# A change to a kernel

A Trainium2 kernel in raw Bass. Each change is traced through the code before it is run; then its result is given, and at the end why.

## The inputs

From the reference program:

~~~python
D_MODEL = 1024
BATCH = 1
SEQ = 512
DEPTH = 1
GRID_W = 64
NA_HEADS = 8
NA_HEAD_DIM = 64
NA_WIDTH = NA_HEADS * NA_HEAD_DIM
NA_WIN_ROWS = 8
NA_WIN_COLS = 16
DIFF_HEADS = 4
DIFF_HEAD_DIM = 64
DIFF_V_DIM = 2 * DIFF_HEAD_DIM
DIFF_QK = DIFF_HEADS * 2 * DIFF_HEAD_DIM
DIFF_WIDTH = DIFF_HEADS * DIFF_V_DIM
MIX_WIDTH = NA_WIDTH + DIFF_WIDTH
IN_WIDTH = 3 * NA_WIDTH + 2 * DIFF_QK + DIFF_WIDTH
IN_SPLITS = (NA_WIDTH, 2 * NA_WIDTH, 3 * NA_WIDTH, 3 * NA_WIDTH + DIFF_QK, 3 * NA_WIDTH + 2 * DIFF_QK)
ATTN_BLOCK = 128
T5_BUCKETS = 32
T5_MAX_DIST = 128
PEER_HEADS = 8
PEER_NKEYS = 128
PEER_N = PEER_NKEYS * PEER_NKEYS
PEER_DKEY = 256
PEER_TOPK = 16
PEER_CHUNK = 128
LN_EPS = 1e-5
DN_ALPHA = (2.0 * DEPTH) ** 0.25
DN_BETA = (8.0 * DEPTH) ** -0.25
NEG_BIG = -1e30
kernel_name = "hybrid_natten_diffattn_peer_encoder"
_drawn_inputs = setup_inputs
def setup_inputs(seed: int = 0) -> dict:
    key = jax.random.key(seed)
    ks = jax.random.split(key, 24)
    nrm = jax.random.normal
    f32 = jnp.float32
    d = D_MODEL
    return {
        "x": nrm(ks[0], (BATCH, SEQ, d), f32),
        "c": nrm(ks[1], (BATCH, d), f32),
        "w_ada": nrm(ks[2], (DEPTH, d, 6 * d), f32) * (0.2 * d ** -0.5),
        "b_ada": nrm(ks[3], (DEPTH, 6 * d), f32) * 0.01,
        "w_in": nrm(ks[4], (DEPTH, d, IN_WIDTH), f32) * d ** -0.5,
        "w_out": nrm(ks[5], (DEPTH, MIX_WIDTH, d), f32) * (MIX_WIDTH ** -0.5 * DN_BETA),
        "na_rpb": nrm(ks[6], (DEPTH, NA_HEADS, 2 * NA_WIN_ROWS - 1, 2 * NA_WIN_COLS - 1), f32) * 0.1,
        "t5_bias": nrm(ks[7], (T5_BUCKETS, DIFF_HEADS), f32) * 0.1,
        "lambda_q1": nrm(ks[8], (DEPTH, DIFF_HEAD_DIM), f32) * 0.1,
        "lambda_k1": nrm(ks[9], (DEPTH, DIFF_HEAD_DIM), f32) * 0.1,
        "lambda_q2": nrm(ks[10], (DEPTH, DIFF_HEAD_DIM), f32) * 0.1,
        "lambda_k2": nrm(ks[11], (DEPTH, DIFF_HEAD_DIM), f32) * 0.1,
        "diff_subln": 1.0 + 0.02 * nrm(ks[12], (DEPTH, DIFF_V_DIM), f32),
        "ln1_g": 1.0 + 0.02 * nrm(ks[13], (DEPTH, d), f32),
        "ln1_b": 0.02 * nrm(ks[14], (DEPTH, d), f32),
        "w_query": nrm(ks[15], (DEPTH, d, PEER_HEADS * PEER_DKEY), f32) * d ** -0.5,
        "sub_keys": nrm(ks[16], (DEPTH, 2, PEER_NKEYS, PEER_DKEY // 2), f32) * (PEER_DKEY // 2) ** -0.5,
        "expert_down": nrm(ks[17], (DEPTH, PEER_N, d), f32) * d ** -0.5,
        "expert_up": nrm(ks[18], (DEPTH, PEER_N, d), f32) * DN_BETA,
        "ln2_g": 1.0 + 0.02 * nrm(ks[19], (DEPTH, d), f32),
        "ln2_b": 0.02 * nrm(ks[20], (DEPTH, d), f32),
    }
def setup_inputs(seed=0):
    import zlib
    import numpy as np
    out = dict(_drawn_inputs(seed))
    spreads = {}
    factors = {'na_rpb': 2.71,
     'lambda_k1': 4.971,
     'lambda_q2': 5.427,
     'diff_subln': 2.797,
     'ln2_g': 2.835,
     'ln2_b': 2.949}
    for name, (base, spread) in spreads.items():
        noise = np.random.default_rng([zlib.crc32(name.encode()), seed]).standard_normal(out[name].shape)
        drawn = base * np.exp(spread * noise) if base else spread * noise
        out[name] = __import__('jax').numpy.asarray(drawn.astype(out[name].dtype))
    for name, factor in factors.items():
        out[name] = (out[name] * factor).astype(out[name].dtype)
    return out
~~~

## The kernel

This version passes the check below. Parts that the changes do not touch are left out, as marked.

~~~python
import math
from contextlib import ExitStack
import numpy as np
import concourse.bass as bass
from concourse import mybir
F32 = mybir.dt.float32
U32 = mybir.dt.uint32
ALU = mybir.AluOpType
ACT = mybir.ActivationFunctionType
AX_X = mybir.AxisListType.X
P = 128
D = 1024
SEQ = 512
TILES = SEQ // P
KB = D // P
HALF = 512
GRID_W = 64
GRID_H = SEQ // GRID_W
NA_HEADS, DH = 8, 64
WIN_ROWS, WIN_COLS = 8, 16
RPB_R, RPB_C = 2 * WIN_ROWS - 1, 2 * WIN_COLS - 1
DIFF_HEADS = 4
T5_BUCKETS, T5_MAX_DIST = 32, 128
PEER_HEADS, NKEYS, TOPK = 8, 128, 16
LN_EPS = 1e-5
ALPHA = 2.0 ** 0.25
# ... lines 27 to 33 stand in the diff
SETS = HEADS * TOPK
ADA_CHUNKS, IN_CHUNKS = 12, 6
ADA_FIRST = 4
IN_ORDER = [2, 5, 3, 4, 0, 1]
ADA_ON_DVE = [KB, KB, 5, 5]
STREAM = [("ada", i) for i in range(ADA_FIRST)]
for _i in range(IN_CHUNKS):
    STREAM += [("proj", IN_ORDER[_i])] + [("ada", i) for i in range(ADA_FIRST + 2 * _i, min(ADA_FIRST + 2 * _i + 2, ADA_CHUNKS))]
CHUNKS = len(STREAM)
# ... lines 43 to 60 stand in the diff
        if n == 0:
            g += [("t5_line", (s,)) for s in range(2)]
            g += [("keys_t", ())]
    for a in range(len(ATT) + 3):
        if a < len(ATT):
# ... lines 66 to 91 left out
    for c, t, first in QUERY_AT:
# ... lines 93 to 96 left out
    if slot in KEYS_AT:
        return ("key_scores", KEYS_AT[slot])
    if slot in U_AT:
# ... lines 100 to 102 left out
GROUPS = FIRST_GROUPS + [group_at(i) for i in range(SETS) if group_at(i)]
INDEX = {g: i for i, g in enumerate(GROUPS)}
# ... lines 105 to 114 left out
    for at in range(SETS + UP_LAG):
# ... lines 116 to 120 left out
PLACE_OF, LAST_USE, USES = {}, {}, {}
# ... lines 122 to 141 left out
EVAC = [evacuated(g) for g in range(len(GROUPS))]
# ... lines 143 to 146 left out
def build(nc, x, c, w_ada, b_ada, w_in, w_out, na_rpb, t5_bias, lambda_q1, lambda_k1, lambda_q2,
# ... lines 148 to 150 left out
    with ctx:
        def sb(name, shape, dt=F32):
            return ctx.enter_context(nc.sbuf_tensor(name, shape, dt))
        def sem(name):
            return ctx.enter_context(nc.semaphore(name))
        x_sb = sb("x_sb", [P, TILES, D])
        region_q, region_w = 16 * HALF, WSLOTS * KB * HALF
        big = sb("big", [P, region_q + region_w + 2 * D + KB * SEQ + 4096])
        at = region_q + region_w
        ln_tmp = big[:, at:at + 2 * D].rearrange("p (a d) -> p a d", a=2)
        region_h = big[:, at + 2 * D:at + 2 * D + KB * SEQ]
        misc = big[:, at + 2 * D + KB * SEQ:at + 2 * D + KB * SEQ + 4096]
        region_qw = big[:, 0:region_q + region_w]
        region_v = sb("region_v", [P, TILES, D])
        mods = sb("mods", [P, 4, D])
        ident = sb("ident", [P, P])
        keys_t = sb("keys_t", [P, 2, NKEYS])
        subln = sb("subln", [P, P])
        expert_idx = sb("expert_idx", [P, TILES * PEER_HEADS * TOPK], U32)
        small = sb("small", [P, 64])
        stats = sb("stats", [P, 2, 6])
        cols = sb("cols", [P, 3 * KB])
# ... lines 173 to 179 stand in the diff
        pool_sum = region_h[:, ADA_FIRST * HALF:(ADA_FIRST + 2) * HALF].rearrange("p (i n) -> p i n", i=2)
# ... lines 181 to 187 stand in the diff
        keys_nat = region_qw[:, 6144:6144 + 2 * P].rearrange("p (a k) -> p a k", a=2)
        mix_t = region_qw[:, 0:2048].rearrange("p (r k s) -> p r k s", r=2, k=KB)
        diag = region_qw[:, 0:2048].rearrange("p (r m) -> p r m", r=TOPK)
        ln1_rows = region_qw[:, 2048:4096].rearrange("p (a d) -> p a d", a=2)
        u_t = region_qw[:, 4096:6144].rearrange("p (k s) -> p k s", k=KB)
        dots = region_qw[:, 6144:6656]
        gate_arg = region_qw[:, 6656:7168]
        w_flat = [big[:, region_q + i * KB * HALF:region_q + (i + 1) * KB * HALF] for i in range(WSLOTS)]
        w_slot = [w.rearrange("p (k n) -> p k n", k=KB) for w in w_flat]
        t5_bias_sb = w_flat[T5_SLOT][:, 0:DIFF_HEADS * T5_SPAN].rearrange("p (h j) -> p h j", h=DIFF_HEADS)
# ... lines 198 to 210 stand in the diff
        probs_t = misc[:, 3072:4096].rearrange("p (r k s) -> p r k s", r=2, k=4)
        key_scores = misc[:, 0:2048].rearrange("p (t h n) -> p t h n", t=2, h=4)
        query_t = misc[:, 2048:3072].rearrange("p (b s) -> p b s", b=4)
        match = misc[:, 3072:3584].rearrange("p (a k e) -> p a k e", a=2, k=TOPK)
        cand = misc[:, 3072:3328]
# ... lines 216 to 243 left out
        sums = ln_tmp[:, 0, :]
        lam_in = ln_tmp[:, 0, 0:4 * DH].rearrange("p (a d) -> p a d", a=4)
        pair = [ctx.enter_context(nc.psum_tensor(f"pair{i}", [P, D], F32)) for i in range(4)]
        bank = [pair[i // 2][:, (i % 2) * HALF:(i % 2 + 1) * HALF] for i in range(BANKS)]
        u_cur = pair[3]
        def bank_of(g):
# ... lines 250 to 257 stand in the diff
        t5_in = sem("t5_in")
        keys_in = sem("keys_in")
        norm_ready = sem("norm_ready")
        mod_summed = sem("mod_summed")
        mod_ready = sem("mod_ready")
        pool_summed = sem("pool_summed")
        t5_ready = sem("t5_ready")
        x_in = sem("x_in")
        rows_in = sem("rows_in")
        mods_in = sem("mods_in")
        w_in_slot = [sem(f"w_in_slot{i}") for i in range(WSLOTS)]
        pe_group = sem("pe_group")
        act_evac = sem("act_evac")
        dve_evac = sem("dve_evac")
        ones_set = sem("ones_set")
# ... lines 273 to 279 stand in the diff
        c_exp_done = sem("c_exp_done")
        c_ready = sem("c_ready")
        shift_ready = sem("shift_ready")
        lam_sum = sem("lam_sum")
# ... lines 284 to 309 left out
        stored = sem("stored")
        first_attention = INDEX[("scores", (0, 0))]
        block = ctx.enter_context(nc.Block())
        @block.sync
        def _(sp):
# ... lines 315 to 321 stand in the diff
            sp.dma_start(keys_nat, sub_keys[0].rearrange("a n k -> n a k")).then_inc(keys_in, 16)
            def chunk_used(n):
                kind, i = STREAM[n]
                if n < ADA_FIRST:
                    sp.wait_ge(mod_summed, 1)
                elif kind == "ada":
                    sp.wait_ge(ada_summed, i + 1)
                else:
                    sp.wait_ge(pe_group, INDEX[("proj", (n, i, 3))] + 1)
            def load_chunk(n):
                kind, i = STREAM[n]
                src = (w_ada if kind == "ada" else w_in)[0, :, i * HALF:(i + 1) * HALF]
                if n >= WSLOTS:
                    chunk_used(n - WSLOTS)
                sp.dma_start(w_slot[n % WSLOTS], src.rearrange("(k p) n -> p k n", p=P))\
                  .then_inc(w_in_slot[n % WSLOTS], 16)
            for n in range(WSLOTS):
                load_chunk(n)
# ... lines 340 to 396 stand in the diff
                             .rearrange("(k p) n -> p k n", p=P)).then_inc(w_in_slot[QUERY_SLOT[c]], 16)
            load_query(2, ("query", (0, 3, 1, 1)))
            load_query(3, ("query", (1, 3, 1, 1)))
            load_query(0, ("query", (2, 3, 0, 2)))
            load_query(1, ("query", (3, 3, 0, 2)))
            sp.wait_ge(u_ready, TILES)
            for i, v in enumerate((ln2_g, ln2_b)):
                sp.dma_start(ln2_rows[:, i, :], v[0].partition_broadcast(P)).then_inc(ln2_in, 16)
            load_query(2, ("query", (0, 3, 2, 2)))
# ... lines 406 to 413 stand in the diff
            def link(ins):
                steps[0] += 1
                ins.then_inc(pool_step, 1)
                pool.wait_ge(pool_step, steps[0])
            nc.gpsimd.memset(rpb_t, 1.0).then_inc(ones_set, 1)
# ... lines 419 to 424 left out
            def sum_blocks(n):
                pool.wait_ge(w_in_slot[n], 16)
# ... lines 427 to 446 left out
            def wait_for_place(gather):
# ... lines 448 to 450 left out
                kind, at = before
                if kind == "down":
                    pool.wait_ge(dot_done, at + 1)
                else:
                    pool.wait_ge(up_done, at + 1)
            last = len(ATT) - 1
            pool.wait_ge(dve_evac, EVAC[INDEX[("values", (last,))]][1])
            pool.wait_ge(pe_group, INDEX[("values", (last,))] + 1)
            for n, gather in enumerate(GATHERS):
                kind, at = gather
                place = PLACE_OF[gather]
                if kind == "down" and at % TOPK == 0:
                    pool.wait_ge(idx_ready, at // TOPK + 1)
                if n == FIRST_SETS:
                    pool.wait_ge(pe_group, INDEX[("out", (TILES - 1, 1))] + 1)
                wait_for_place(gather)
                nc.gpsimd.indirect_dma_start(
                    places[place], None, (expert_down if kind == "down" else expert_up)[0],
                    bass.IndirectOffsetOnAxis(expert_idx[:, at:at + 1], 0)).then_inc(place_in_use[place], 16)
        @block.tensor
        def _(pe):
            def product(ps, pairs):
                last = None
                for i, (a, b) in enumerate(pairs):
                    last = nc.tensor.matmul(ps, a, b, start=(i == 0), stop=(i == len(pairs) - 1))
                return last
# ... lines 477 to 488 left out
            def wait_for_bank(g):
                before = before_in_bank(g)
                if before is not None and GROUPS[g] != ("h_dve", (6,)):
                    on_dve, count = EVAC[before]
                    pe.wait_ge(dve_evac if on_dve else act_evac, count)
            def query_weights(c, first, n):
                loads = {(0, 0): 1, (0, 1): 1, (1, 0): 1, (1, 1): 1, (2, 0): 2, (3, 0): 2, (0, 2): 3, (1, 2): 3,
                         (2, 2): 4, (3, 2): 4}[c, first]
                slot = QUERY_SLOT[c]
                pe.wait_ge(w_in_slot[slot], 16 * (STREAM_LOADS[slot] + loads))
                for t in range(first, first + n):
                    pe.wait_ge(act_evac, EVAC[INDEX[("u_t", (t, 1))]][1])
            def query_part(ps, c, b, first, n, k):
                lo = (first % 2) * P
# ... lines 503 to 510 left out
            def key_products(ps, c, t):
                lo = (t % 2) * P
                pe.wait_ge(act_evac, EVAC[INDEX[query_of(c, t)]][1])
# ... lines 514 to 517 left out
            for g, (kind, args) in enumerate(FIRST_GROUPS):
# ... lines 519 to 523 left out
                elif kind == "rpb_cols":
                    pe.wait_ge(rpb_in, 16)
                    last = nc.tensor.transpose(ps[0:RPB_C, 0:NA_HEADS * RPB_R], rpb_nat,
                                               ident[0:NA_HEADS * RPB_R, 0:NA_HEADS * RPB_R])
                elif kind == "na_table":
                    j, = args
# ... lines 530 to 542 stand in the diff
                        last = nc.tensor.transpose(ps[:, a * P:(a + 1) * P], keys_nat[:, a, :], ident[:, :])
                elif kind == "ada":
                    _, i, _ = args
                    pe.wait_ge(ada_summed, i + 1)
                    last = product(ps[:, :], [(ones, ada_sum[:, i % 2, :])])
                elif kind in ("h_act", "h_dve"):
                    k, = args
                    if k == 0:
                        pe.wait_ge(norm_ready, TILES)
                    for t in range(TILES):
                        last = nc.tensor.transpose(ps[:, t * P:(t + 1) * P], x_norm[:, t, k * P:(k + 1) * P], ident[:, :])
                elif kind == "proj":
                    n, which, b = args
                    if g == FIRST_PROJ:
                        pe.wait_ge(act_evac, EVAC[INDEX[("h_act", (KB - 1,))]][1])
                        pe.wait_ge(dve_evac, EVAC[INDEX[("h_dve", (KB - 2,))]][1])
                    if b == 0:
                        pe.wait_ge(w_in_slot[n % WSLOTS], 16 * (n // WSLOTS + 1))
# ... lines 561 to 565 left out
                elif kind == "scores":
                    a, m = args
                    t, h = ATT[a]
                    if h < NA_HEADS:
                        part, q_at, k_at = (h % 2) * DH, h // 2, 4 + h // 2
                    else:
# ... lines 572 to 586 stand in the diff
                    a, = args
# ... lines 588 to 594 stand in the diff
                    for i in range(4):
                        k = 4 * s + i
                        last = nc.tensor.transpose(ps[:, i * P:(i + 1) * P], mixed[:, t, k * P:(k + 1) * P], ident[:, :])
                elif kind == "out":
                    t, s = args
                    pe.wait_ge(act_evac, EVAC[INDEX[("mix_t", (t, 1))]][1])
                    if t == 0:
                        pe.wait_ge(w_in_slot[OUT_SLOT[s]], 16 * (STREAM_LOADS[OUT_SLOT[s]] + 1))
# ... lines 603 to 605 left out
                elif kind == "query":
                    c, b, first, n = args
# ... lines 608 to 613 left out
                last.then_inc(pe_group, 1)
# ... lines 615 to 619 left out
            pe.wait_ge(act_evac, firsts_act)
            pe.wait_ge(dve_evac, EVACS_DVE)
            for at in range(SETS):
# ... lines 623 to 626 left out
                place = PLACE_OF["up", at]
                pe.wait_ge(diag_done, at + 1)
                pe.wait_ge(place_in_use[place], 16 * USES["up", at])
# ... lines 630 to 635 left out
                if step:
                    c, first, b, k = step
# ... lines 638 to 643 left out
                    if k == KB - 1:
                        last.then_inc(pe_group, 1)
                elif group_at(at):
# ... lines 647 to 650 left out
                    last.then_inc(pe_group, 1)
        @block.scalar
        def _(act):
            act.wait_ge(dve_evac, EVAC[INDEX[("cols", ())]][1])
            nc.scalar.activation(c_exp, c_col, ACT.Exp, scale=-1.0).then_inc(c_exp_done, 1)
            def ln_deviation(n):
                act.wait_ge(ln_var, n + 1)
                nc.scalar.activation(ln_std[:, 0:1], mean_var[:, 1:2], ACT.Sqrt, bias=eps).then_inc(ln_dev, 1)
# ... lines 659 to 667 left out
            def evacuate(g):
                kind, args = GROUPS[g]
                ps = bank_of(g)
                act.wait_ge(pe_group, g + 1)
                if kind == "u_t":
                    t, s = args
                    lo = (t % 2) * P
                    dst = u_t[:, 4 * s:4 * s + 4, lo:lo + P]
                    ps = ps.rearrange("p (k s) -> p k s", k=4)
                elif kind == "query":
                    c, b, first, n = args
                    lo = (first % 2) * P
                    dst = query_t[:, b, lo:lo + n * P]
                    ps = ps[:, 0:n * P]
                else:
                    c, t = args
                    dst = key_scores[:, t % 2, 2 * (c % 2):2 * (c % 2) + 2, :]
# ... lines 685 to 689 left out
                nc.scalar.activation(dst, ps, ACT.Copy).then_inc(act_evac, 1)
            for g, (kind, args) in enumerate(FIRST_GROUPS):
                ps = bank_of(g)
                if kind in ("u_t", "query", "key_scores"):
# ... lines 694 to 700 left out
                    if (kind, args) == ("query", (1, 0, 1, 1)):
                        expert_gelu(0)
                        gate(1)
                    evacuate(g)
# ... lines 705 to 713 stand in the diff
                    continue
# ... lines 715 to 721 stand in the diff
                                             scale=rstd4[:, t:t + 1]).then_inc(norm_ready, 1)
                act.wait_ge(pe_group, g + 1)
                if kind == "h_act":
                    k, = args
                    act.wait_ge(mod_ready, 1)
                    nc.scalar.activation(h_t[:, k, :], ps[:, :], ACT.Identity, bias=mod_cols[:, k:k + 1],
                                         scale=mod_cols[:, KB + k:KB + k + 1]).then_inc(act_evac, 1)
                    continue
# ... lines 730 to 739 stand in the diff
                    dst = keys_t[:, :, :].rearrange("p a n -> p (a n)")
                elif kind == "proj":
                    _, which, b = args
                    if (which, b) == (0, 0):
                        act.wait_ge(na_written, 16)
                    if which % 3 == 2:
# ... lines 746 to 760 stand in the diff
                    at = head * TOPK + j
                    if at >= TOPK:
                        act.wait_ge(up_done, at - TOPK + 1)
                    nc.scalar.activation(diag[:, j, :], ident[:, :], ACT.Copy,
                                         scale=weights[:, head % 2, j:j + 1]).then_inc(diag_done, 1)
                    if at >= EVAC_AFTER and group_at(at - EVAC_AFTER):
                        evacuate(INDEX[group_at(at - EVAC_AFTER)])
            def deviation(t):
                act.wait_ge(var2_ready, t + 1)
                nc.scalar.activation(rstd4[:, 0:1], mean_var[:, 1:2], ACT.Sqrt, bias=eps).then_inc(sqrt_done, 1)
            act.wait_ge(pe_group, INDEX[("out", (TILES - 1, 1))] + 1)
# ... lines 772 to 784 left out
        def _(dve):
# ... lines 786 to 796 left out
            def ln_step(t, step):
# ... lines 798 to 802 left out
                elif step in (2, 6):
                    dve.wait_ge(ln_dev, 2 * t + 1 + step // 6)
                    link(v.reciprocal(ln_std[:, 1:2], ln_std[:, 0:1]))
                    dst = x1 if step == 2 else tmp
# ... lines 807 to 810 left out
                elif step == 7:
                    v.tensor_tensor(u_sb[:, t, :], tmp, mods[:, 1, :], ALU.add).then_inc(u_ready, 1)
            def add_mix(t):
                for s in range(2):
                    g = INDEX[("out", (t, s))]
                    if (t, s) == (0, 0):
                        dve.wait_ge(dve_evac, EVAC[LAST_ADA][1])
# ... lines 818 to 820 left out
                    dve.wait_ge(pe_group, g + 1)
                    v.tensor_tensor(y, bank_of(g), mods[:, 0, s * HALF:(s + 1) * HALF], ALU.mult).then_inc(dve_evac, 1)
                    dve.wait_ge(dve_evac, EVAC[g][1])
# ... lines 824 to 839 left out
            dve.wait_ge(pe_group, g + 1)
            v.tensor_copy(cols[:, :], bank[g % BANKS][:, 0:3 * KB]).then_inc(dve_evac, 1)
            g = INDEX[("rpb_cols", ())]
            dve.wait_ge(ones_set, 1)
            dve.wait_ge(pe_group, g + 1)
# ... lines 845 to 852 stand in the diff
                link(last)
                link(v.bn_aggr(mean_var4[:, t, :], stats[:, :, :]))
            v.tensor_copy(var4, mean_var4[:, :, 1]).then_inc(var_ready, 1)
# ... lines 856 to 863 left out
            def sum_chunk(n):
                at = STREAM.index(("ada", n))
                dve.wait_ge(w_in_slot[at % WSLOTS], 16 * (at // WSLOTS + 1))
                if n >= ADA_FIRST + 2:
                    dve.wait_ge(dve_evac, EVAC[INDEX[("ada", (STREAM.index(("ada", n - 2)), n - 2, 0))]][1])
# ... lines 869 to 885 left out
            for g, (kind, args) in enumerate(GROUPS):
                ps = bank_of(g)
                if kind == "ada":
                    at, n, _ = args
                    if n < ADA_CHUNKS - 1:
                        sum_chunk(n + 1)
                    dve.wait_ge(pe_group, g + 1)
                    if n == ADA_FIRST:
                        dve.wait_ge(mods_in, 16)
                    part, s = n // 2, n % 2
                    dst = mods[:, part - 2, s * HALF:(s + 1) * HALF]
                    v.scalar_tensor_tensor(out=dst, in0=ps[:, :], scalar=0.0 if part == 3 else 1.0, in1=dst,
                                           op0=ALU.add, op1=ALU.add).then_inc(dve_evac, 1)
                elif kind == "h_dve":
                    k, = args
                    dve.wait_ge(pe_group, g + 1)
                    v.tensor_scalar(h_t[:, k, :], ps[:, :], mod_cols[:, KB + k:KB + k + 1], mod_cols[:, k:k + 1],
                                    ALU.mult, ALU.add).then_inc(dve_evac, 1)
# ... lines 904 to 912 left out
                        sum_chunk(ADA_FIRST)
                elif kind == "scores":
                    a, m = args
# ... lines 916 to 933 stand in the diff
                    v.tensor_scalar_mul(max_neg[:, slot:slot + 1], row_max[:, slot:slot + 1], -1.0)\
                     .then_inc(max_ready, 1)
                elif kind == "values":
                    a, = args
                    t, h = ATT[a]
                    dve.wait_ge(pe_group, g + 1)
                    if h < NA_HEADS:
                        slot = (a % 3) * 2
                        v.tensor_scalar(mixed[:, t, h * DH:(h + 1) * DH], ps[:, 0:DH], row_inv[:, slot:slot + 1],
                                        None, ALU.mult).then_inc(dve_evac, 1)
                    else:
                        lo = HALF + (h - NA_HEADS) * P
                        v.tensor_copy(mixed[:, t, lo:lo + P], ps[:, 0:P]).then_inc(dve_evac, 1)
                    if h == NA_HEADS + DIFF_HEADS - 1:
                        dve.wait_ge(dve_evac, EVAC[g][1])
# ... lines 949 to 961 left out
            def choose(head, step):
                t, h = HEAD_AT[head]
                h0, h1 = key_scores[:, t % 2, h % 4, 0:NKEYS], key_scores[:, t % 2, h % 4, NKEYS:2 * NKEYS]
                lo = 0 if step < 3 else 8
                top, where = top_v[:, :, lo:lo + 8], top_i[:, :, lo:lo + 8]
                if step == 0 and head % 2 == 0:
                    dve.wait_ge(act_evac, EVAC[INDEX[("key_scores", (h // 2, t))]][1])
# ... lines 969 to 1019 left out
            def residual(t):
# ... lines 1021 to 1023 left out
                for s in range(2):
                    half = slice(s * HALF, (s + 1) * HALF)
# ... lines 1026 to 1033 left out
                v.bn_aggr(mean_var, stats[:, :, :]).then_inc(var2_ready, 1)
            def finish(t):
                dve.wait_ge(sqrt_done, t + 1)
                link(v.reciprocal(rstd4[:, 1:2], rstd4[:, 0:1]))
# ... lines 1038 to 1044 stand in the diff
            for step in range(8):
                ln_step(0, step)
            add_mix(1)
            for step in range(TOPK):
# ... lines 1049 to 1052 left out
            for head in range(HEADS):
# ... lines 1054 to 1059 left out
                for j in range(TOPK):
                    at = head * TOPK + j
                    place = PLACE_OF["down", at]
                    dve.wait_ge(place_in_use[place], 16 * USES["down", at])
                    v.tensor_tensor_reduce(out=places[place], in0=places[place], in1=u_cur[:, :], scale=1.0,
                                           scalar=0.0, op0=ALU.mult, op1=ALU.add,
                                           accum_out=dots[:, at:at + 1]).then_inc(dot_done, 1)
# ... lines 1067 to 1084 left out
def finish_maps(v, dve, link, a, row_inv, row_sum, exp_done, neg_lambda, probs, diff_done):
    lo = (a % 3) * 2
# ... lines 1087 to 1089 left out
    if n == 2:
        link(v.tensor_tensor(row_inv[:, lo + 1:lo + 2], row_inv[:, lo + 1:lo + 2], neg_lambda, ALU.mult))
        link(v.tensor_scalar(probs[:, a % 3, 1, :], probs[:, a % 3, 1, :], row_inv[:, lo + 1:lo + 2], None, ALU.mult))
        v.scalar_tensor_tensor(out=probs[:, a % 3, 0, :], in0=probs[:, a % 3, 0, :], scalar=row_inv[:, lo:lo + 1],
                               in1=probs[:, a % 3, 1, :], op0=ALU.mult, op1=ALU.add).then_inc(diff_done, 1)
def na_placement():
    col = np.arange(GRID_W)
    start = np.clip(col - WIN_COLS // 2, 0, GRID_W - WIN_COLS)
    valid = (col[None] >= start[:, None]) & (col[None] < start[:, None] + WIN_COLS)
    off = np.clip(col[None] - col[:, None], -(WIN_COLS - 1), WIN_COLS - 1) + WIN_COLS - 1
    place = np.zeros((T5_BUCKETS, GRID_W, GRID_W), np.float32)
# ... lines 1101 to 1107 stand in the diff
    exact = half // 2
    n = np.abs(rel)
    far = np.maximum(n, 1).astype(np.float32)
    large = exact + (np.log(far / np.float32(exact)) / np.float32(math.log(T5_MAX_DIST / exact))
                     * np.float32(half - exact)).astype(np.int32)
# ... lines 1113 to 1117 left out
def kernel(**inputs):
# ... lines 1119 to 1124 left out
    arrays, args = {}, []
    for name, a in given.items():
        arrays[f"in_{name}"] = a
        args.append(nc.dram_tensor(f"in_{name}", a.shape, mybir.dt.from_np(a.dtype), kind="ExternalInput").ap())
    args.append(nc.dram_tensor("out_x", (1, SEQ, D), F32, kind="ExternalOutput").ap())
# ... lines 1130 to 1132 left out
~~~

## The check

Each version is built for the chip and then run in the instruction-level simulator with its race detector on. The run must end, and the outputs must be finite and agree with the reference within bounds. A version can fail by a data race, a semaphore race, a deadlock, NaN or inf, wrong values, a read of memory that it has not written, or a refusal by the build. The simulator fills memory that was never written with NaN and refuses most reads of bytes that still belong to an earlier tile. The race detector takes semaphore waits and drains, with what follows from them, as order. Queue order serves between TensorE's matmuls and transposes, except in the row-tile case below; on another engine it does not order a compute instruction's write after an earlier compute instruction's read, whatever the distance. It also counts as data races, when nothing orders them, two engines on one PSUM bank and 32-partition quadrant, reads included; two matmuls from different row tiles of one tiling mode into one bank and quadrant; and two Pool instructions in which different Q7 cores both read or both write the same 16 partitions, the cores being counted from each operand's start partition. A wait on an engine's compute instruction covers its earlier compute instructions. Most reads of SBUF or PSUM bytes last written under another tensor's name are refused, padding included.

## Change 1, to the kernel above

~~~diff
--- before.py
+++ after.py
@@ -27,7 +27,13 @@
 LAMBDA_INIT = 0.8 - 0.6 * math.exp(-0.0)
 NEG_BIG = -1e30
 REMOVED = -3.4e38
-T5_SPAN = SEQ + 3 * P
+T5_SPAN = SEQ + 3 * (P // 8)
+T5_COPIES = P // GRID_H
+COLS = P // GRID_H
+OCTET = 8 * GRID_H
+NEAR = [[0, 1, 2, 3], [2, 3, 4, 1], [4, 5, 6, 3], [4, 5, 6, 7]]
+WINDOW = 4 * OCTET
+NA_ROW = NA_HEADS * RPB_R * 8
 BANKS = 6
 WSLOTS = 5
 HEADS = TILES * PEER_HEADS
@@ -43,18 +49,25 @@
 HEAD_ORDER = [0, 1, 8, 2, 3, 9, 4, 5, 10, 6, 7, 11]
 ATT = [(t, h) for t in range(TILES) for h in HEAD_ORDER]
 STREAM_LOADS = [len(range(i, CHUNKS, WSLOTS)) for i in range(WSLOTS)]
-NA_BIAS_SLOT = [0, 1]
+NA_SLOT = 0
 T5_SLOT = 3
 OUT_SLOT = [2, 4]
-QUERY_SLOT = [0, 1, 0, 1]
+QUERY_SLOT = [1, 0, 1, 0]
 FIRST_PLACES, PLACES = 8, 16
 UP_LAG = TOPK + 3
 WEIGH_AT = 2
 def maps_of(a):
     return 1 if ATT[a][1] < NA_HEADS else 2
+NA_TABLE = [0, 1, 1, 0]
+NA_LOAD = [0, 1, 1, 2]
+def key_blocks(a):
+    return WINDOW // P if ATT[a][1] < NA_HEADS else SEQ // P
+def octet_runs(t):
+    near = NEAR[t]
+    return [(near[0], 4, 0)] if t in (0, TILES - 1) else [(near[0], 3, 0), (near[3], 1, 3)]
 def phase_a_groups():
     g = [("cols", ()), ("rpb_cols", ())]
-    g += [("na_table", (j,)) for j in range(8)]
+    g += [("na_table", (j,)) for j in range(4)]
     g += [("h_act" if k % 3 == 1 else "h_dve", (k,)) for k in range(KB)]
     for n, (kind, i) in enumerate(STREAM[ADA_FIRST:]):
         g += [(kind, (n + ADA_FIRST, i, b)) for b in range(4 if kind == "proj" else 1)]
@@ -173,7 +186,7 @@
         mod_cols = sb("mod_cols", [P, 2 * KB])
         mean_var4 = sb("mean_var4", [P, TILES, 2])
         shift4 = sb("shift4", [P, TILES])
-        t5_rep = sb("t5_rep", [T5_BUCKETS, P])
+        t5_rep = sb("t5_rep", [T5_BUCKETS, DIFF_HEADS * T5_COPIES])
         h_t = region_h[:, :].rearrange("p (k s) -> p k s", k=KB)
         mixed = region_h[:, :].rearrange("p (t d) -> p t d", t=TILES)
         first_sum = region_h[:, 0:ADA_FIRST * HALF].rearrange("p (i n) -> p i n", i=ADA_FIRST)
@@ -181,7 +194,7 @@
         pool_tmp = region_h[:, (ADA_FIRST + 2) * HALF:(ADA_FIRST + 3) * HALF]
         ln2_rows = mods[:, 1:3, :]
         qk_t = region_qw[:, 0:16 * HALF].rearrange("p (b s) -> p b s", s=HALF)
-        na_stage = region_qw[:, 0:4096]
+        na_stage = region_qw[:, 0:2 * NA_ROW].rearrange("p (g n) -> p g n", g=2)
         t5_place_sb = region_qw[0:T5_BUCKETS, 4096:4096 + D]
         rpb_t = region_qw[0:T5_BUCKETS, 5120:5120 + NA_HEADS * RPB_R]
         t5_lhs = region_qw[0:T5_BUCKETS, 5248:5248 + DIFF_HEADS]
@@ -198,13 +211,14 @@
         places = [region_v[:, i, :] for i in range(4)]
         for slot in (T5_SLOT,) + tuple(OUT_SLOT):
             places += [w_flat[slot][:, i * D:(i + 1) * D] for i in range(4)]
-        na_place_sb = mods[0:T5_BUCKETS, :, :].rearrange("p t d -> p (t d)")
+        na_place_sb = mods[0:T5_BUCKETS, 0:2, :].rearrange("p t (e m) -> p (t e) m", m=2 * P)
+        na_bias = w_flat[NA_SLOT].rearrange("p (i o h s) -> p i o h s", i=2, h=NA_HEADS, o=4)
         v_sb = region_v
         u_sb = region_h[:, :].rearrange("p (t d) -> p t d", t=TILES)
         x_norm = region_v
         ada_sum = misc[:, 0:1024].rearrange("p (r n) -> p r n", r=2)
         ones = misc[:, 3072:3200]
-        t5_line = misc[:, 1024:2048]
+        t5_line = misc[0:DIFF_HEADS * T5_COPIES, 1024:2048]
         rpb_nat = misc[0:NA_HEADS * RPB_R, 2048:2048 + RPB_C]
         rows_nat = misc[0:3 * KB, 2080:2080 + P]
         probs = misc[:, 0:3072].rearrange("p (r m s) -> p r m s", r=3, m=2)
@@ -250,8 +264,8 @@
             return spare_bank if GROUPS[g] == ("h_dve", (6,)) else bank[bank_at(g)]
         mod_ps = pair[3][:, 0:2 * KB]
         spare_bank = pair[3][:, HALF:D]
-        na_scr = nc.dram_tensor("na_scr", [GRID_W * NA_HEADS * RPB_R * GRID_W], F32, kind="Internal")
-        t5_scr = nc.dram_tensor("t5_scr", [DIFF_HEADS * P * (D + 1)], F32, kind="Internal")
+        na_scr = nc.dram_tensor("na_scr", [GRID_W * 4 * NA_ROW], F32, kind="Internal")
+        t5_scr = nc.dram_tensor("t5_scr", [DIFF_HEADS * T5_COPIES * D], F32, kind="Internal")
         cols_in = sem("cols_in")
         place_in = sem("place_in")
         rpb_in = sem("rpb_in")
@@ -273,7 +287,7 @@
         consts = sem("consts")
         na_written = sem("na_written")
         t5_written = sem("t5_written")
-        na_bias_in = [sem(f"na_bias_in{i}") for i in range(2)]
+        na_bias_in = [sem(f"na_bias_in{i}") for i in range(3)]
         t5_bias_in = sem("t5_bias_in")
         ln1_in = sem("ln1_in")
         ln2_in = sem("ln2_in")
@@ -315,7 +329,9 @@
             sp.dma_start(rows_nat[0:KB, :], c.rearrange("a (k p) -> (a k) p", p=P)).then_inc(cols_in, 16)
             sp.dma_start(rows_nat[KB:3 * KB, :], b_ada[0, 0:2 * D].rearrange("(k p) -> k p", p=P)).then_inc(cols_in, 16)
             sp.dma_start(rpb_nat, na_rpb[0].rearrange("h r c -> (h r) c")).then_inc(rpb_in, 16)
-            sp.dma_start(x_sb[:, :, :], x[0].rearrange("(t p) d -> p t d", p=P)).then_inc(x_in, 16)
+            for r in range(GRID_H):
+                sp.dma_start(x_sb[r::GRID_H, :, :], x[0, r * GRID_W:(r + 1) * GRID_W, :]
+                             .rearrange("(t p) d -> p t d", p=COLS)).then_inc(x_in, 16)
             sp.dma_start(na_place_sb, na_place).then_inc(place_in, 16)
             sp.dma_start(t5_place_sb, t5_place).then_inc(t5_in, 16)
             sp.dma_start(t5_lhs, t5_bias).then_inc(t5_in, 16)
@@ -340,57 +356,46 @@
             for i, v in enumerate((lambda_q1, lambda_k1, lambda_q2, lambda_k2)):
                 sp.dma_start(lam_in[:, i, :], v[0].partition_broadcast(P)).then_inc(rows_in, 16)
             sp.dma_start(subln[:, :], diff_subln[0].partition_broadcast(P)).then_inc(rows_in, 16)
-            sp.wait_ge(pe_group, INDEX[("na_table", (7,))] + 1)
+            sp.wait_ge(pe_group, INDEX[("na_table", (3,))] + 1)
             sp.dma_start(mods[:, :, :], b_ada[0, 2 * D:6 * D].partition_broadcast(P)
                          .rearrange("p (a d) -> p a d", a=4)).then_inc(mods_in, 16)
             for n in range(WSLOTS, WSLOTS + 3):
                 load_chunk(n)
             for n in range(WSLOTS + 3, WSLOTS + 5):
                 load_chunk(n)
-            sp.wait_ge(act_evac, EVAC[INDEX[("na_table", (7,))]][1])
-            sp.dma_start(bass.AP(na_scr, 0, [[GRID_W, NA_HEADS * RPB_R], [NA_HEADS * RPB_R * GRID_W, GRID_W],
-                                             [1, GRID_W]]),
-                         na_stage[0:NA_HEADS * RPB_R, :].rearrange("p (c e) -> p c e", c=GRID_W))\
-              .then_inc(na_written, 16)
-            sp.wait_ge(act_evac, EVAC[INDEX[("t5_line", (1,))]][1])
-            for q in range(4):
-                sp.dma_start(bass.AP(t5_scr, q * (P // 4) * (D + 1), [[P * (D + 1), DIFF_HEADS], [D + 1, P // 4], [1, D]]),
-                             t5_line).then_inc(t5_written, 16)
             for n in range(WSLOTS + 5, CHUNKS):
                 load_chunk(n)
-            def load_na_bias(t):
-                for half in range(2):
-                    r = 2 * t + half
-                    sp.dma_start(w_flat[NA_BIAS_SLOT[t % 2]][64 * half:64 * half + 64, :].rearrange("p (h s) -> p h s", h=NA_HEADS),
-                                 bass.AP(na_scr, (WIN_ROWS - 1 - r) * GRID_W,
-                                         [[NA_HEADS * RPB_R * GRID_W, GRID_W], [RPB_R * GRID_W, NA_HEADS],
-                                          [1, SEQ]])).then_inc(na_bias_in[t % 2], 16)
+            def load_na_bias(i, t):
+                for r in range(GRID_H):
+                    sp.dma_start(na_bias[r::GRID_H, i, :, :, :].rearrange("p o h s -> p (o h) s"),
+                                 bass.AP(na_scr, t * COLS * 4 * NA_ROW + (GRID_H - 1 - r) * 8,
+                                         [[4 * NA_ROW, COLS], [RPB_R * 8, 4 * NA_HEADS], [1, OCTET]]))\
+                      .then_inc(na_bias_in[NA_LOAD[t]], 16)
+            last_chunk = [i + WSLOTS * (STREAM_LOADS[i] - 1) for i in range(WSLOTS)]
+            chunk_used(last_chunk[NA_SLOT])
             sp.wait_ge(na_written, 16)
-            last_chunk = [i + WSLOTS * (STREAM_LOADS[i] - 1) for i in range(WSLOTS)]
-            chunk_used(last_chunk[NA_BIAS_SLOT[0]])
-            load_na_bias(0)
+            load_na_bias(0, 0)
+            load_na_bias(1, 1)
             chunk_used(last_chunk[T5_SLOT])
-            sp.wait_ge(t5_written, 64)
-            sp.dma_start(t5_bias_sb, bass.AP(t5_scr, P - 1, [[D, P], [P * (D + 1), DIFF_HEADS], [1, T5_SPAN]]))\
-              .then_inc(t5_bias_in, 16)
-            chunk_used(last_chunk[NA_BIAS_SLOT[1]])
-            load_na_bias(1)
-            for i, slot in enumerate(OUT_SLOT):
+            sp.wait_ge(t5_written, 16)
+            for r in range(GRID_H):
+                sp.dma_start(t5_bias_sb[r::GRID_H, :, :],
+                             bass.AP(t5_scr, (GRID_H - 1 - r) * GRID_W,
+                                     [[D - 1, COLS], [T5_COPIES * D, DIFF_HEADS], [1, T5_SPAN]])).then_inc(t5_bias_in, 16)
+            chunk_used(last_chunk[QUERY_SLOT[0]])
+            sp.dma_start(w_slot[QUERY_SLOT[0]], w_query[0, :, 0:HALF].rearrange("(k p) n -> p k n", p=P))\
+              .then_inc(w_in_slot[QUERY_SLOT[0]], 16)
+            for i, slot in reversed(list(enumerate(OUT_SLOT))):
                 chunk_used(last_chunk[slot])
                 sp.dma_start(w_slot[slot], w_out[0, :, i * HALF:(i + 1) * HALF]
                              .rearrange("(k p) n -> p k n", p=P)).then_inc(w_in_slot[slot], 16)
-            for t in range(2, TILES):
-                a = ATT.index((t - 2, NA_HEADS - 1))
-                sp.wait_ge(dve_evac, EVAC[INDEX[("scores", (a, 0))]][1])
-                load_na_bias(t)
-            sp.wait_ge(dve_evac, EVAC[INDEX[("scores", (ATT.index((TILES - 2, NA_HEADS - 1)), 0))]][1])
-            sp.dma_start(w_slot[0], w_query[0, :, 0:HALF].rearrange("(k p) n -> p k n", p=P))\
-              .then_inc(w_in_slot[0], 16)
+            sp.wait_ge(dve_evac, EVAC[INDEX[("scores", (ATT.index((0, NA_HEADS - 1)), 0))]][1])
+            load_na_bias(0, 3)
             sp.wait_ge(dve_evac, EVAC[INDEX[("scores", (len(ATT) - 1, maps_of(len(ATT) - 1) - 1))]][1])
             for i, v in enumerate((ln1_g, ln1_b)):
                 sp.dma_start(ln1_rows[:, i, :], v[0].partition_broadcast(P)).then_inc(ln1_in, 16)
-            sp.dma_start(w_slot[1], w_query[0, :, HALF:D].rearrange("(k p) n -> p k n", p=P))\
-              .then_inc(w_in_slot[1], 16)
+            sp.dma_start(w_slot[QUERY_SLOT[1]], w_query[0, :, HALF:D].rearrange("(k p) n -> p k n", p=P))\
+              .then_inc(w_in_slot[QUERY_SLOT[1]], 16)
             def load_query(c, last_use):
                 sp.wait_ge(pe_group, INDEX[last_use] + 1)
                 sp.dma_start(w_slot[QUERY_SLOT[c]], w_query[0, :, c * HALF:(c + 1) * HALF]
@@ -406,8 +411,10 @@
             load_query(3, ("query", (1, 3, 2, 2)))
             for t in range(TILES):
                 sp.wait_ge(y_ready, t + 1)
-                sp.dma_start(out[0, t * P:(t + 1) * P, :], ln_tmp[:, 1, :]).then_inc(stored, 16)
-            sp.wait_ge(stored, 16 * TILES)
+                for r in range(GRID_H):
+                    sp.dma_start(out[0, r * GRID_W + t * COLS:r * GRID_W + (t + 1) * COLS, :],
+                                 ln_tmp[r::GRID_H, 1, :]).then_inc(stored, 16)
+            sp.wait_ge(stored, 16 * GRID_H * TILES)
         @block.gpsimd
         def _(pool):
             steps = [0]
@@ -530,13 +537,17 @@
                     if j == 0:
                         pe.wait_ge(place_in, 16)
                         pe.wait_ge(dve_evac, EVAC[INDEX[("rpb_cols", ())]][1])
-                    last = product(ps[0:NA_HEADS * RPB_R, :], [(rpb_t, na_place_sb[:, j * HALF:(j + 1) * HALF])])
+                    half, heads = j // 2, slice((j % 2) * NA_ROW // 16, (j % 2 + 1) * NA_ROW // 16)
+                    rows = ps[:, 0:NA_ROW // 2].rearrange("p (m e) -> p m e", e=8)
+                    for e in range(8):
+                        last = nc.tensor.matmul(rows[:, :, e], na_place_sb[:, e, half * P:(half + 1) * P],
+                                                rpb_t[:, heads], start=True, stop=True)
                 elif kind == "t5_line":
                     s, = args
                     if s == 0:
                         pe.wait_ge(t5_in, 32)
                         pe.wait_ge(t5_ready, 1)
-                    last = product(ps[:, :], [(t5_rep[:, :], t5_place_sb[:, s * HALF:(s + 1) * HALF])])
+                    last = product(ps[0:DIFF_HEADS * T5_COPIES, :], [(t5_rep[:, :], t5_place_sb[:, s * HALF:(s + 1) * HALF])])
                 elif kind == "keys_t":
                     pe.wait_ge(keys_in, 16)
                     for a in range(2):
@@ -572,15 +583,21 @@
                         part, q_at, k_at = m * DH, 8 + h - NA_HEADS, 12 + h - NA_HEADS
                     if g == first_attention:
                         pe.wait_ge(act_evac, EVAC[LAST_PROJ][1])
-                    last = product(ps[:, :], [(qk_t[part:part + DH, q_at, t * P:(t + 1) * P],
-                                               qk_t[part:part + DH, k_at, :])])
+                    query = qk_t[part:part + DH, q_at, t * P:(t + 1) * P]
+                    if h >= NA_HEADS:
+                        last = product(ps[:, :], [(query, qk_t[part:part + DH, k_at, :])])
+                    else:
+                        for first, n, at in octet_runs(t):
+                            last = nc.tensor.matmul(ps[:, at * OCTET:(at + n) * OCTET], query,
+                                                    qk_t[part:part + DH, k_at, first * OCTET:(first + n) * OCTET],
+                                                    start=True, stop=True)
                 elif kind == "probs_t":
                     a, = args
                     if maps_of(a) == 1:
                         pe.wait_ge(exp_done, MAPS_BEFORE[a + 1])
                     else:
                         pe.wait_ge(diff_done, DIFFS_BEFORE[a + 1])
-                    for k in range(4):
+                    for k in range(key_blocks(a)):
                         last = nc.tensor.transpose(ps[:, k * P:(k + 1) * P],
                                                    probs[:, a % 3, 0, k * P:(k + 1) * P], ident[:, :])
                 elif kind == "values":
@@ -588,7 +605,15 @@
                     t, h = ATT[a]
                     pe.wait_ge(act_evac, EVAC[INDEX[("probs_t", (a,))]][1])
                     lo, n = (h * DH, DH) if h < NA_HEADS else (HALF + (h - NA_HEADS) * P, P)
-                    last = product(ps[:, 0:n], [(probs_t[:, a % 2, k, :], v_sb[:, k, lo:lo + n]) for k in range(4)])
+                    if h >= NA_HEADS:
+                        last = product(ps[:, 0:n], [(probs_t[:, a % 2, k, :], v_sb[:, k, lo:lo + n]) for k in range(4)])
+                    elif t in (0, TILES - 1):
+                        last = product(ps[:, 0:n], [(probs_t[:, a % 2, k, :], v_sb[:, NEAR[t][2 * k] // 2, lo:lo + n])
+                                                    for k in range(2)])
+                    else:
+                        last = product(ps[:, 0:n], [(probs_t[:, a % 2, 0, :], v_sb[:, t, lo:lo + n]),
+                                                    (probs_t[0:OCTET, a % 2, 1, :], v_sb[0:OCTET, t + 1, lo:lo + n]),
+                                                    (probs_t[OCTET:P, a % 2, 1, :], v_sb[OCTET:P, t - 1, lo:lo + n])])
                 elif kind == "mix_t":
                     t, s = args
                     pe.wait_ge(mixed_ready, t + 1)
@@ -705,9 +730,14 @@
                     continue
                 if kind == "scores":
                     a, m = args
+                    h = ATT[a][1]
                     slot = (a % 3) * 2 + m
                     act.wait_ge(max_ready, MAPS_BEFORE[a] + m + 1)
-                    nc.scalar.activation(probs[:, a % 3, m, :], probs[:, a % 3, m, :], ACT.Exp,
+                    raw, exps = probs[:, a % 3, m, :], probs[:, a % 3, m, :]
+                    if h < NA_HEADS:
+                        raw = probs[:, a % 3, 1, 0:WINDOW].rearrange("p (o r e) -> p o r e", o=4, r=GRID_H)
+                        exps = probs[:, a % 3, 0, 0:WINDOW].rearrange("p (o e r) -> p o r e", o=4, r=GRID_H)
+                    nc.scalar.activation(exps, raw, ACT.Exp,
                                          bias=max_neg[:, slot:slot + 1],
                                          accum_out=row_sum[:, slot:slot + 1]).then_inc(exp_done, 1)
                 if kind in ON_DVE:
@@ -715,7 +745,7 @@
                 if g == FIRST_PROJ:
                     act.wait_ge(lam_sum, 2)
                     nc.scalar.activation(lam, lam, ACT.Exp).then_inc(lam_exp, 1)
-                if kind == "na_table" and args[0] == 4:
+                if kind == "na_table" and args[0] == 2:
                     act.wait_ge(shift_ready, 1)
                     for t in range(TILES):
                         nc.scalar.activation(x_norm[:, t, :], x_sb[:, t, :], ACT.Identity, bias=shift4[:, t:t + 1],
@@ -730,10 +760,11 @@
                 scale = 1.0
                 if kind == "na_table":
                     j, = args
-                    ps = ps[0:NA_HEADS * RPB_R, :]
-                    dst = na_stage[0:NA_HEADS * RPB_R, j * HALF:(j + 1) * HALF]
+                    ps = ps[:, 0:NA_ROW // 2]
+                    dst = na_stage[:, j // 2, (j % 2) * NA_ROW // 2:(j % 2 + 1) * NA_ROW // 2]
                 elif kind == "t5_line":
                     s, = args
+                    ps = ps[0:DIFF_HEADS * T5_COPIES, :]
                     dst = t5_line[:, s * HALF:(s + 1) * HALF]
                 elif kind == "keys_t":
                     ps = ps[:, 0:2 * NKEYS]
@@ -746,15 +777,27 @@
                         dst = v_sb[:, b, (which // 3) * HALF:(which // 3 + 1) * HALF]
                     else:
                         dst = qk_t[:, (which // 3) * 8 + (which % 3) * 4 + b, :]
+                        if which == 1:
+                            dst = dst.rearrange("p (o r e) -> p o e r", o=8, r=GRID_H)
+                            ps = ps.rearrange("p (o e r) -> p o e r", o=8, r=GRID_H)
                         if which % 3 == 0:
                             scale = DH ** -0.5
                 elif kind == "probs_t":
                     a, = args
-                    dst = probs_t[:, a % 2, :, :].rearrange("p k s -> p (k s)")
+                    ps = ps[:, 0:key_blocks(a) * P]
+                    dst = probs_t[:, a % 2, 0:key_blocks(a), :].rearrange("p k s -> p (k s)")
                 elif kind == "mix_t":
                     t, s = args
                     dst = mix_t[:, t % 2, 4 * s:4 * s + 4, :].rearrange("p k s -> p (k s)")
-                nc.scalar.activation(dst, ps if kind in ("keys_t", "na_table") else ps[:, :], ACT.Copy, scale=scale).then_inc(act_evac, 1)
+                nc.scalar.activation(dst, ps, ACT.Copy, scale=scale).then_inc(act_evac, 1)
+                if (kind, args) == ("na_table", (3,)):
+                    act.wait_ge(act_evac, EVAC[g][1])
+                    nc.scalar.dma_start(bass.AP(na_scr, 0, [[NA_ROW, P], [P * NA_ROW, 2], [1, NA_ROW]]), na_stage)\
+                      .then_inc(na_written, 16)
+                if (kind, args) == ("t5_line", (1,)):
+                    act.wait_ge(act_evac, EVAC[g][1])
+                    nc.scalar.dma_start(bass.AP(t5_scr, 0, [[D, DIFF_HEADS * T5_COPIES], [1, D]]), t5_line)\
+                      .then_inc(t5_written, 16)
             def diagonals(head):
                 act.wait_ge(weight_done, head + 1)
                 for j in range(TOPK):
@@ -845,8 +888,8 @@
             v.tensor_copy(rpb_t[0:RPB_C, :], bank[g % BANKS][0:RPB_C, 0:NA_HEADS * RPB_R]).then_inc(dve_evac, 1)
             dve.wait_ge(t5_in, 32)
             v.tensor_copy(t5_rep[:, :].rearrange("p (h r) -> p h r", h=DIFF_HEADS),
-                          t5_lhs.unsqueeze(2).to_broadcast([T5_BUCKETS, DIFF_HEADS, P // DIFF_HEADS])).then_inc(t5_ready, 1)
-            dve.wait_ge(x_in, 16)
+                          t5_lhs.unsqueeze(2).to_broadcast([T5_BUCKETS, DIFF_HEADS, T5_COPIES])).then_inc(t5_ready, 1)
+            dve.wait_ge(x_in, 16 * GRID_H)
             for t in range(TILES):
                 for s in range(2):
                     last = v.bn_stats(stats[:, s, :], x_sb[:, t, s * HALF:(s + 1) * HALF])
@@ -916,18 +959,24 @@
                     t, h = ATT[a]
                     slot = (a % 3) * 2 + m
                     if g == first_attention:
-                        dve.wait_ge(t5_written, 64)
-                    if h == 0:
-                        dve.wait_ge(na_bias_in[t % 2], 32 * (t // 2 + 1))
+                        dve.wait_ge(t5_written, 16)
+                    if h == 0 and t != 2:
+                        dve.wait_ge(na_bias_in[NA_LOAD[t]], 16 * GRID_H)
                     if (t, h) == (0, NA_HEADS):
-                        dve.wait_ge(t5_bias_in, 16)
+                        dve.wait_ge(t5_bias_in, 16 * GRID_H)
+                    keys = key_blocks(a) * P
+                    scored = ps[:, 0:keys]
                     if h < NA_HEADS:
-                        bias = w_flat[NA_BIAS_SLOT[t % 2]][:, h * SEQ:(h + 1) * SEQ]
+                        bias = na_bias[:, NA_TABLE[t], :, h, :]
+                        scored = scored.rearrange("p (o s) -> p o s", o=4)
+                        dst = probs[:, a % 3, 1, 0:keys].rearrange("p (o s) -> p o s", o=4)
                     else:
-                        lo = SEQ - P - t * P
-                        bias = t5_bias_sb[:, h - NA_HEADS, lo:lo + SEQ]
+                        lo = (TILES - 1 - t) * COLS
+                        bias = t5_bias_sb[:, h - NA_HEADS, lo:lo + SEQ].rearrange("p (r e) -> p e r", r=GRID_H)
+                        scored = scored.rearrange("p (e r) -> p e r", r=GRID_H)
+                        dst = probs[:, a % 3, m, :].rearrange("p (e r) -> p e r", r=GRID_H)
                     dve.wait_ge(pe_group, g + 1)
-                    v.tensor_tensor_reduce(out=probs[:, a % 3, m, :], in0=ps[:, :], in1=bias, scale=1.0,
+                    v.tensor_tensor_reduce(out=dst, in0=scored, in1=bias, scale=1.0,
                                            scalar=-3.0e38, op0=ALU.add, op1=ALU.max,
                                            accum_out=row_max[:, slot:slot + 1]).then_inc(dve_evac, 1)
                     dve.wait_ge(dve_evac, EVAC[g][1])
@@ -1038,7 +1087,7 @@
                 link(v.tensor_scalar(sums, sums, mean_var[:, 0:1], rstd4[:, 1:2], ALU.subtract, ALU.mult))
                 link(v.tensor_tensor(sums, sums, ln2_rows[:, 0, :], ALU.mult))
                 if t > 0:
-                    dve.wait_ge(stored, 16 * t)
+                    dve.wait_ge(stored, 16 * GRID_H * t)
                 v.tensor_tensor(ln_tmp[:, 1, :], sums, ln2_rows[:, 1, :], ALU.add).then_inc(y_ready, 1)
             dve.wait_ge(consts, 2)
             add_mix(0)
@@ -1101,7 +1150,9 @@
     for o in range(RPB_C):
         place[o] = (off == o) & valid
     place[RPB_C] = np.where(valid, 0.0, NEG_BIG)
-    return place.reshape(T5_BUCKETS, GRID_W * GRID_W)
+    near = np.array([NEAR[i // COLS] for i in range(GRID_W)])
+    place = place.reshape(T5_BUCKETS, GRID_W, 8, 8)[:, col[:, None], near, :]
+    return np.ascontiguousarray(place.transpose(0, 3, 1, 2).reshape(T5_BUCKETS, 8 * 4 * GRID_W))
 def t5_placement():
     rel = np.arange(D) - (SEQ - 1)
     half = T5_BUCKETS // 2
~~~

### Trace

1. The diff, hunk by hunk.
- Constants: `T5_SPAN` 560, `T5_COPIES` 16, `COLS` 16, `OCTET` 64, `NEAR`, `WINDOW` 256, `NA_ROW` 960.
- Slots and groups: `NA_SLOT` 0, `QUERY_SLOT` [1, 0, 1, 0], four `na_table` groups, `key_blocks`, `octet_runs`.
- Buffers: `t5_rep` [32, 64], `na_stage` [P, 2, 960], `na_place_sb` [32, 8, 256], `na_bias` in slot 0, `t5_line` on 64 partitions, smaller scratch tensors, three `na_bias_in`.
- Sync queue: eight x loads, bias loads per row, query weights re-slotted, out weights loaded in reversed order, eight stores per tile.
- PE: strided `na_table` matmuls, 64-row `t5_line`, octet runs in scores, fewer transposes, split `values` products.
- ACT: permuted exp, permuted K evacuation, two DMAs from the scalar queue.
- DVE: new counts and bias views. Host: `na_placement` gathers octets.

2. Token order. `x_sb[r::GRID_H]` puts token r*64 + t*16 + c at partition 8c + r of tile t. On chip the index is therefore col*8 + r. Stores use the inverse: `ln_tmp[r::GRID_H, 1, :]` to `r * GRID_W + t * COLS`. The eight loads raise `x_in` to 128 and DVE waits for `16 * GRID_H` = 128. Stores wait for 128*t and finally 512. Only t tiles have been issued when the 128*t wait is made, so these counts cannot be met early.

3. Does `NEAR` cover the windows? Tile 0 needs columns 0 to 22 and has octets 0-3. Tile 1 needs 8 to 38 and has 2, 3, 4, 1. Tile 2 needs 24 to 54 and has 4, 5, 6, 3. Tile 3 needs 40 to 63 and has 4-7. Tiles 1 and 2 are translates of each other, so `NA_TABLE = [0, 1, 1, 0]` may share table 1. Covered.

4. NA table. The host index is e*256 + q*4 + o. Each matmul takes lhsT [32, 128] and rhs `rpb_t[:, heads]` [32, 60] into 60 columns at step 8. Eight such starts clear bits in the bank, but nothing accumulates there, and the Trainium skill's PSUM page says only bits are cleared. The scratch index is (q*4 + o)*960 + (h*15 + rr)*8 + e. The load starts at `(GRID_H - 1 - r) * 8`, so rr = 7 - r + key row, which is correct. `na_bias` takes 2*4*8*64 = 4096 elements, exactly the slot. The [32, 8, 256] destination against a [32, 2048] source keeps the element count, as the old 3-D scratch write from 2-D `t5_line` did.

5. K order. `which == 1` stores keys as (o r e), so NA scores come out in the (r, e) order of the bias. Exp reads (o r e) from map 1 and writes (o e r) to map 0, which is V's order. Could the map 1 write at a race with the ACT read at a-3? DVE waits for `pe_group` of scores(a). If probs_t(a-3) precedes it on PE, that transpose's `exp_done` or `diff_done` wait covers the earlier readers. The order of the attention groups is in left-out lines; the three-slot rotation already relied on it.

6. Slots. Last chunks are 15, 16, 17, 13, 14 for slots 0 to 4. Slot 0's bias follows `chunk_used(15)`, and slot 1's query weights follow `chunk_used(16)`. Slots 0 and 1 both have four stream loads, so `query_weights` counts still fit. The t = 3 table replaces table 0 after scores of (0, 7), the last NA head of tile 0, and has its own semaphore. Query chunk 1 enters slot 0 after all scores. No cycle appears.

7. Scratch DMAs. ACT waits for `act_evac` before each. `na_written` still guards proj (0, 0), which overwrites `na_stage`. `t5_written` is 16 from one DMA, matched by both waiters.

8. T5 offsets. Row (h*16 + c) of `t5_scr` holds the line for j = 0..1023, where rel = j - 511. The load offset is `(GRID_H - 1 - r) * GRID_W` with step `D - 1`, so the loaded element s has j = 448 - 64r - c + s. With lo = (3 - t)*16 and key s - lo, the result is j = key - query + 496, where 511 is needed. Check r = c = t = key = 0: s = 48, j = 496, rel = -15 instead of 0. The old code gave 127 + 384 = 511. Nothing in `lo` or the printed `rel` line supplies the missing 15. For r = 7, c = 15, s = 0 the read even falls in the previous row's tail, which is finite. The largest index is 448 + 15345 + 49152 + 559 = 65504 < 65536, so it stays in bounds. Every diff head receives a bias shifted by 15 tokens. This perturbs attention and then the top-k expert choice: wrong values, visible only in the final comparison.

9. `values` for NA heads. Tiles 0 and 3 use two full K = 128 products. Tiles 1 and 2 issue three matmuls in one `product`, all into `ps[:, 0:64]`:
`probs_t[:, a % 2, 0, :]` with `v_sb[:, t]`, K = 128;
`probs_t[0:OCTET, a % 2, 1, :]` with `v_sb[0:OCTET, t + 1]`, partitions 0-63;
`probs_t[OCTET:P, a % 2, 1, :]` with `v_sb[OCTET:P, t - 1]`, partitions 64-127.
The data is right: for t = 1, octets 2 and 3 come from tile 1, octet 4 from the lower half of tile 2 and octet 1 from the upper half of tile 0.
Is the order right? The second and third matmuls have K = 64 and start at partitions 0 and 64, which are two row tiles of one tiling mode. Both write all four quadrants of the same bank. `product` has no wait between pairs, and the increment sits only on the last matmul. The Trainium skill's PSUM page states that two TensorE writes from different row tiles of one mode into one bank and quadrant collide, and that software must synchronise them. The check names exactly this as a data race and withdraws queue order across row tiles. No line closes it. It is met at the first NA head of tile 1.

10. Do the scores have the same problem? Within one group both octet runs use the same `part`, hence one row tile. Different heads reuse a bank only after `wait_for_bank`. The `na_table` matmuls all start at partition 0. These are ordered.

11. Weighing. Two faults hold on every schedule. The row-tile conflict in `values` for tiles 1 and 2 arises during the run, while the T5 offset short by 15 shows only when outputs are compared. The race is met first, so the forecast is a data race, with wrong values as the second candidate.

Verdict before the run: it fails with a data race (chance of passing: 2 in 100).

### Result

The version failed with a data race.

~~~text
PsumBankConflict: PSUM bank conflict (core 0): PE WRITE(pair0) and the earlier PE WRITE(pair0) both use PSUM bank 0, partitions 0-31, and nothing orders them: the earlier instruction is PE instruction #388 and engine PE is only synchronized with PE instructions through #378. PSUM collision: two Tensor Engine matmuls from different row tiles (stationary operands at SBUF partitions 0 and 64, tiling mode 64x128) write the same PSUM bank quadrant (partitions 0-127 and 0-127) without ordering. The PE array runs different row tiles of one tiling mode concurrently; on trn2 this is NRT error 1004 (PSUM_COLLISION) at 4 or more fp32 columns per matmul and silently wrong sums at 1-2 columns.
Prior Instruction I-4909 :  PE Matmult out=[dt.float32@pair0_set:[[1024, 128], [1, 64]]] in=[dt.float32@region_v_set+2048:[[4096, 64], [1, 64]], dt.float32@big_set+38016:[[38912, 64], [1, 128]]] start_tensor_calc=False stop_tensor_calc=False tile_size=(64, 128) tile_position=(0, 0) 
Current Instruction I-4910 :  PE Matmult out=[dt.float32@pair0_set:[[1024, 128], [1, 64]]] in=[dt.float32@region_v_set+262144:[[4096, 64], [1, 64]], dt.float32@big_set+2528384:[[38912, 64], [1, 128]]] start_tensor_calc=False stop_tensor_calc=True tile_size=(64, 128) tile_position=(64, 0)  update:S[pe_group]++1
~~~

## Trying a fix

Step 9 found it: I-4909 and I-4910 are its K = 64 products at SBUF partitions 0 and 64, both into pair0's bank 0. A semaphore wait or an explicit drain between them would order them. Step 8 found the second fault; `COLS - 1` supplies its missing 15.

~~~diff
--- before.py
+++ after.py
@@ -286,4 +286,5 @@
         ones_set = sem("ones_set")
         consts = sem("consts")
+        row_tile_done = sem("row_tile_done")
         na_written = sem("na_written")
         t5_written = sem("t5_written")
@@ -381,5 +382,5 @@
             for r in range(GRID_H):
                 sp.dma_start(t5_bias_sb[r::GRID_H, :, :],
-                             bass.AP(t5_scr, (GRID_H - 1 - r) * GRID_W,
+                             bass.AP(t5_scr, (GRID_H - 1 - r) * GRID_W + COLS - 1,
                                      [[D - 1, COLS], [T5_COPIES * D, DIFF_HEADS], [1, T5_SPAN]])).then_inc(t5_bias_in, 16)
             chunk_used(last_chunk[QUERY_SLOT[0]])
@@ -477,4 +478,5 @@
         @block.tensor
         def _(pe):
+            row_tiles = [0]
             def product(ps, pairs):
                 last = None
@@ -612,7 +614,12 @@
                                                     for k in range(2)])
                     else:
-                        last = product(ps[:, 0:n], [(probs_t[:, a % 2, 0, :], v_sb[:, t, lo:lo + n]),
-                                                    (probs_t[0:OCTET, a % 2, 1, :], v_sb[0:OCTET, t + 1, lo:lo + n]),
-                                                    (probs_t[OCTET:P, a % 2, 1, :], v_sb[OCTET:P, t - 1, lo:lo + n])])
+                        nc.tensor.matmul(ps[:, 0:n], probs_t[:, a % 2, 0, :], v_sb[:, t, lo:lo + n],
+                                         start=True, stop=False)
+                        nc.tensor.matmul(ps[:, 0:n], probs_t[0:OCTET, a % 2, 1, :], v_sb[0:OCTET, t + 1, lo:lo + n],
+                                         start=False, stop=False).then_inc(row_tile_done, 1)
+                        row_tiles[0] += 1
+                        pe.wait_ge(row_tile_done, row_tiles[0])
+                        last = nc.tensor.matmul(ps[:, 0:n], probs_t[OCTET:P, a % 2, 1, :],
+                                                v_sb[OCTET:P, t - 1, lo:lo + n], start=False, stop=True)
                 elif kind == "mix_t":
                     t, s = args
~~~

The wait puts the product at partition 64 after the completion of the one at partition 0, while only the first product starts the bank, so all three still add. One increment precedes each wait, 16 in all, so no count deadlocks. The T5 sum becomes 511 and its largest index 65519, inside 65536. The main remaining risks are a race in the later attention groups, whose order rests on left-out lines, and a wrong order of the exponentials. Chance of passing: 80 in 100.

The patched version passed the check.

The run confirms the pass with both mends in the simulator's check; it was not run on a chip. It does not prove the `COLS - 1` hunk, which no run tested alone. The patch cures the conflict with needed order, at 16 waits, and keeps the octet windows. It gives up the overlap of the two half products, and PE's later instructions wait as well. Another mend, not run here, is a second bank for one half, with its own `start=True`, added at evacuation by a separate VectorE instruction, since one such instruction may take at most one tensor from PSUM.

## Why change 1 failed

The rule comes from the check and the Trainium skill's PSUM page: two matmuls from different row tiles of one tiling mode may not write one bank and quadrant unless something other than queue order separates them. Before the change, each `values` group was four products over all 128 rows, so no second row tile existed and queue order served.

A chip would be harmed: at 64 fp32 columns the page gives error 1004, measured at 4 or more.

The trace in hindsight. The forecast of a data race was right. Step 9 decided it and holds: it named the pair of products and tile 1 as the first place. Step 8's second fault recounts correctly, and the patched version adds the missing 15; the effect of that fault by itself was not run. Step 5 leaned on the left-out order of the attention groups, and said so. The patched version keeps the reordered keys, the octet tables and the new slots, and its pass gives no sign against steps 2 to 7 in the simulator.

To carry over. When a change makes partial-partition matmuls write one PSUM bank and quadrant, whether they accumulate or not and whatever columns they use, check the start partitions and the tiling modes of their stationary operands: two 64-row operands that start at 0 and 64 are different row tiles, and where both matmuls have one tiling mode (here 64x128), TensorE queue order does not keep them apart.
